# A change to a kernel

A Trainium2 kernel in raw Bass. Each change is traced through the code before it is run; then its result is given, and at the end why.

## The inputs

From the reference program:

~~~python
D_MODEL = 1024
BATCH = 1
SEQ = 256
DEPTH = 2
N_A = DEPTH // 2
N_B = DEPTH - N_A
N_META = 16
POOL_WINDOWS = (2, 4, 8, 16)
N_POOL_GROUPS = len(POOL_WINDOWS)
POOL_GROUP_DIM = D_MODEL // N_POOL_GROUPS
MAX_WINDOW = max(POOL_WINDOWS)
N_HEADS = 8
QK_NOPE_DIM = 128
QK_ROPE_DIM = 64
V_HEAD_DIM = 128
Q_LORA_RANK = 384
KV_LORA_RANK = 256
ROPE_THETA = 10000.0
ATTN_SCALE = (QK_NOPE_DIM + QK_ROPE_DIM) ** -0.5
Q_BLOCK = 128
N_EXPERT_GROUPS = 4
EXPERTS_PER_GROUP = 8
N_EXPERTS = N_EXPERT_GROUPS * EXPERTS_PER_GROUP
TOP_K_IN_GROUP = 2
D_EXPERT = 256
MOE_GROUP_ROWS = 256
RMS_EPS = 1e-6
NEG_INF = -1e30
D_FF = 2816
NORM_EPS = 1e-6
NSA_HEADS = 8
NSA_KV_HEADS = 2
NSA_GROUP = NSA_HEADS // NSA_KV_HEADS
NSA_HEAD_DIM = 64
CMP_BLOCK = 32
CMP_STRIDE = 16
SEL_BLOCK = 64
SEL_TOPK = 16
WINDOW = 512
FORCE_SCORE = 1e4
SSD_HEADS = 16
SSD_HEAD_DIM = 64
SSD_D_INNER = SSD_HEADS * SSD_HEAD_DIM
SSD_GROUPS = 2
SSD_STATE = 128
SSD_CONV = 4
SSD_CHUNK = 128
SSD_NORM_EPS = 1e-5
def setup_inputs(seed=0):
    out = dict(first_inputs(seed))
    for name, value in second_inputs(seed + 1).items():
        if name != "x":
            out[name + "_2"] = value
    return out
def setup_inputs(seed=0):
    import zlib
    import numpy as np
    out = dict(_drawn_inputs(seed))
    spreads = {}
    factors = {'b_q_norm': 3.362,
     'router_g_bias': 3.202,
     'a_cmp_pe_k_2': 191.128,
     'a_cmp_pe_v_2': 8.0,
     'c_w1_2': 8.0,
     'c_w2_2': 8.0,
     'c_ln_b_2': 5.739,
     'c_k_k_2': 7.438}
    for name, (base, spread) in spreads.items():
        noise = np.random.default_rng([zlib.crc32(name.encode()), seed]).standard_normal(out[name].shape)
        drawn = base * np.exp(spread * noise) if base else spread * noise
        out[name] = __import__('jax').numpy.asarray(drawn.astype(out[name].dtype))
    for name, factor in factors.items():
        out[name] = (out[name] * factor).astype(out[name].dtype)
    return out
~~~

## The kernel

This version passes the check below. Parts that the changes do not touch are left out, as marked.

~~~python
import math
from contextlib import ExitStack
import numpy as np
import concourse.bass as bass
from concourse import mybir
F32 = mybir.dt.float32
F32R = mybir.dt.float32r
ALU = mybir.AluOpType
ACT = mybir.ActivationFunctionType
AX = mybir.AxisListType.X
P = 128
D = 1024
KT = D // P
SEQ = 256
N_META = 16
L1 = SEQ + N_META
Q_TILES_1 = [(0, 128), (128, 128), (256, 16)]
# ... lines 18 to 24 left out
V_DIM = 128
# ... lines 26 to 58 left out
C_ID, C_ONE, C_CAUSAL, C_TRI, C_ROT, C_HEAD = 0, 128, 256, 384, 512, 640
# ... lines 60 to 259 left out
    def at(self, n):
        return self.sem, self.base + n
    def one(self):
        self.given += 1
        return self.sem, 1
# ... lines 265 to 269 left out
class Stream:
    def __init__(self, nc, ins):
        self.nc = nc
        self.W = nc.alloc_sbuf_tensor("w", [P, SLOTS, UNIT], F32)
        self.loaded = [nc.alloc_semaphore(f"unit_loaded_{s}") for s in range(SLOTS + EXTRA + BORROWED)]
        self.units, at = [], {}
# ... lines 276 to 289 left out
        self.slot, self.before, self.turn = [], [], []
# ... lines 291 to 308 left out
    def arrived(self, u):
        return self.loaded[self.slot[u]], 16 * self.turn[u]
    def buf(self, u):
        _, _, rows, n = self.units[u]
        if self.slot[u] < SLOTS:
            return self.W[0:rows, self.slot[u], 0:n]
        if self.slot[u] < SLOTS + EXTRA:
            return self.extra[self.slot[u] - SLOTS][0:rows, 0:n]
        return self.borrowed[self.slot[u] - SLOTS - EXTRA][0][0:rows, 0:n]
# ... lines 318 to 338 left out
class Core:
    def __init__(self, nc, ins):
# ... lines 341 to 345 left out
        with nc.sbuf_tensor("rs", [P, 2, L1], F32) as self.rs:
# ... lines 347 to 351 left out
        self.ps = nc.alloc_psum_tensor("ps", [P, 8, 512], F32)
# ... lines 353 to 357 left out
    def sig(self, name):
        if name not in self.signals:
            self.signals[name] = self.spare.pop() if self.spare else Signal(self.nc, name)
        return self.signals[name].begin()
# ... lines 362 to 369 left out
    def con(self, at, n=P):
        return self.cst[:, at:at + n]
    def col(self, name, i=0, n=1):
        at = VEC_AT[name] + i
# ... lines 374 to 378 left out
    def __init__(self, name, x, store, T=None, tiles=None, by="vector", after=None, onto=None, ready=None):
        self.ready = ready
        self.name, self.x, self.store, self.T, self.token_tiles, self.by, self.after, self.onto = name, x, store, T, tiles, by, after, onto
# ... lines 382 to 388 left out
class Linears:
    def __init__(self, K, group):
        self.K, self.group = K, group
        self.loads = [(g, b) for g in group for b in range(len(g.loads))]
    def run(self, before, banks=8):
        K, nc, S = self.K, self.K.nc, self.K.stream
        made = K.sig("lin_made")
        stored = {"vector": K.sig("lin_stored_v"), "scalar": K.sig("lin_stored_s")}
        units = [S.take(g.name, b) for g, b in self.loads]
        tiles = []
# ... lines 399 to 408 left out
        with nc.Block() as block:
# ... lines 410 to 413 left out
            def _(pe):
                before.tensor(pe)
                seen = set()
                for n, (i, (at, cw, tile)) in enumerate(tiles):
# ... lines 418 to 428 left out
                    for k in range(g.nk):
# ... lines 430 to 432 left out
                        if g.token_tiles:
                            t0, tn = g.token_tiles[tile]
# ... lines 435 to 460 left out
def pool_mixer(K):
    nc, I, S = K.nc, K.ins, K.stream
    gt = KT // POOL_G
    band_unit, w_unit = S.take("pool_band"), S.take("pool_w")
    with ExitStack() as ctx:
        def sb(name, shape):
            return ctx.enter_context(nc.sbuf_tensor(name, shape, F32))
# ... lines 468 to 477 left out
        head, tail, vec_in, given = K.sig("rows_head"), K.sig("rows_tail"), K.sig("vec_given"), K.sig("rows_given")
# ... lines 479 to 496 left out
        def _(pe):
            def mix(g):
                for m in range(gt):
                    f = g * gt + m
                    col = slice(f * P, (f + 1) * P)
# ... lines 502 to 547 left out
        def _(dve):
# ... lines 549 to 553 left out
            dve.wait_ge(*head.at(16))
# ... lines 555 to 559 left out
            dve.wait_ge(*S.arrived(band_unit))
# ... lines 561 to 565 left out
            def store(g):
                f = g * gt + 1
                dve.wait_ge(*mixed.at(f + 1))
                nc.vector.tensor_scalar(pooled[:, f], K.ps[:, f, 0:L1], K.col("a_norm", f), None, ALU.mult).then_inc(*stored_v.one())
# ... lines 570 to 590 left out
def moe(K, layer, gain):
    nc, S = K.nc, K.stream
    with ExitStack() as ctx:
        def sb(name, shape, dt=F32):
            return ctx.enter_context(nc.sbuf_tensor(f"{name}_{layer}", shape, dt))
        gate, pos = sb("gate", [P, 3, N_EXP]), sb("pos", [P, 3, N_EXP])
        count = sb("count", [1, 1], mybir.dt.int32)
        with nc.sbuf_tensor(f"x_all_{layer}", [P, KT + 1, L1], F32) as x_all:
# ... lines 599 to 609 left out
        S.borrowed = [(flat(K.sq), routing["squares_read"]), (flat(K.xn), xn_free.at(1))]
# ... lines 611 to 657 left out
        S.extra, S.borrowed = [], []
def route(K, layer, room, gain, small, gate, pos, count, x, counted, placed, priced, x_taken, xl_made):
# ... lines 660 to 676 left out
    def tensor(pe):
        pe.wait_ge(*S_.arrived(unit))
# ... lines 679 to 688 left out
        def turn(n):
            half, i = divmod(n, 3)
            t0, tn = Q_TILES_1[i]
# ... lines 692 to 696 left out
        for i, (t0, tn) in enumerate(Q_TILES_1):
# ... lines 698 to 700 left out
        for i, (t0, tn) in enumerate(Q_TILES_1):
# ... lines 702 to 706 left out
        for j, (t0, kn_) in enumerate(Q_TILES_1):
# ... lines 708 to 714 left out
    def scalar(act):
        def take(n):
            half, i = divmod(n, 3)
            tn = Q_TILES_1[i][1]
# ... lines 719 to 742 left out
    def vector(dve, choose_first, copy_first, copy_second, copy_last):
# ... lines 744 to 746 left out
        S = lambda a, b: small[:, :, a:b]
# ... lines 748 to 760 left out
        dve.wait_ge(*S_.arrived(unit))
        dve.wait_ge(*by_tokens.at(2))
        for i, (t0, tn) in enumerate(Q_TILES_1):
# ... lines 764 to 818 left out
def experts_in_slots(K, layer, ctx, xs, gate, pos, x, placed, x_taken, xl_made, xn_free, gu, dn, gu_done, dn_done):
    nc, S = K.nc, K.stream
    ET = D_EXP // P
    xh, xl, xr = x
    def sb(name, shape, dt=F32):
        return ctx.enter_context(nc.sbuf_tensor(f"{name}_{layer}", shape, dt))
# ... lines 825 to 837 left out
    def tensor(pe, first=False):
# ... lines 839 to 874 left out
        def gate_up(i, ks, ahead=False):
            for k in ks:
                pe.wait_ge(*S.arrived(gu[KT * i + k]))
                w = S.buf(gu[KT * i + k])
                for j in range(4):
                    R = slice(j * CAP, (j + 1) * CAP)
# ... lines 881 to 891 left out
        def down(i, halves=(0, 1), ks=range(ET)):
            pe.wait_ge(hidT_made.sem, i + 1)
            for half in halves:
                if i:
                    pe.wait_ge(y_split.sem, 2 * i - 1 + half)
                for k in ks:
                    u = dn[4 * i + 2 * half + k]
                    pe.wait_ge(*S.arrived(u))
                    for j in range(4):
                        R = slice(j * CAP, (j + 1) * CAP)
# ... lines 902 to 1078 left out
def experts_over_all(K, layer, ctx, small, room, x_all, xn_free, first_taken, gate, priced, gu, dn, gu_done, dn_done):
    nc, S = K.nc, K.stream
# ... lines 1081 to 1083 left out
    tiles = [flat(buf)[:, n * L1:(n + 1) * L1] for buf in room for n in range(flat(buf).shape[1] // L1)]
    hid, sil = [tiles[ET * j:ET * (j + 1)] for j in range(4)], tiles[4 * ET:5 * ET]
    sg = lambda name: Signal(nc, f"all_{name}_{layer}")
    turned, copied, gate_spread = sg("turned"), sg("copied"), sg("gate_spread")
# ... lines 1088 to 1091 left out
    def tensor(pe):
        pe.wait_ge(*priced.at(1))
        pe.wait_ge(first_taken.sem, 2)
        for i, (t0, tn) in enumerate(Q_TILES_1):
            nc.tensor.matmul(K.ps[:, 6, t0:t0 + tn], small[0:tn, i, 21:22].to_broadcast([tn, P]), K.cst[0:tn, C_ID:C_ID + tn], start=True, stop=True)
        for i, (t0, tn) in enumerate(Q_TILES_1):
            mm = nc.tensor.transpose(K.ps[0:N_EXP, 7, t0:t0 + tn], gate[0:tn, i], K.cst[0:tn, C_ID:C_ID + tn])
        mm.then_inc(turned.sem, 1)
        pe.wait_ge(copied.sem, KT)
        def gate_up(i, j):
# ... lines 1102 to 1106 left out
            for k in range(KT):
                pe.wait_ge(*S.arrived(gu[KT * i + k]))
# ... lines 1109 to 1117 left out
        for n, (i, half, j, m) in enumerate(downs):
# ... lines 1119 to 1124 left out
            for k in range(ET):
                u = dn[4 * i + 2 * half + k]
                pe.wait_ge(*S.arrived(u))
# ... lines 1128 to 1138 left out
    def vector(dve):
        dve.wait_ge(first_taken.sem, 2)
        dve.wait_ge(turned.sem, 1)
# ... lines 1142 to 1182 left out
def mla(K, slots):
    nc = K.nc
    with ExitStack() as ctx:
        oT = ctx.enter_context(nc.sbuf_tensor("mla_oT", [P, HEADS, L1], F32))
        with ExitStack() as early:
            passing = [early.enter_context(nc.sbuf_tensor(name, [P, k, L1], F32)) for name, k in (("mla_hq", KT), ("lat_c", 3), ("cq", 3))]
        def sb(label, shape):
            return ctx.enter_context(nc.sbuf_tensor(label, shape, F32R))
# ... lines 1191 to 1197 left out
def project_heads(K, oT, units, first_parts):
    foh, fol, l3h, l3l = first_parts
    nc, S = K.nc, K.stream
    n, half = KT // 2, slice(FIRST * 256, HEADS * 256)
    with ExitStack() as ctx:
        def sb(label, shape):
            return ctx.enter_context(nc.sbuf_tensor(label, shape, F32R))
# ... lines 1205 to 1209 left out
        pairs = [slice(0, 2), slice(2, 4)]
# ... lines 1211 to 1223 left out
        def _(act):
            def round_half(u):
                act.wait_ge(*S.arrived(units[u]))
                nc.scalar.copy(wh[:, u], S.buf(units[u])[:, half]).then_inc(*w_high.one())
            for pair in pairs:
                nc.scalar.copy(oh[:, pair], oT[:, FIRST + pair.start:FIRST + pair.stop]).then_inc(*x_high.one())
# ... lines 1230 to 1232 left out
        def _(dve):
            def store(m):
                dve.wait_ge(*made.at(m + 1))
                nc.vector.tensor_tensor(K.h[:, m], K.h[:, m], K.ps[:, MLA_BANK[m], 0:L1], ALU.add)
            for i, pair in enumerate(pairs):
                dve.wait_ge(*x_high.at(i + 1))
                nc.vector.tensor_tensor(ol[:, pair], oT[:, FIRST + pair.start:FIRST + pair.stop], oh[:, pair], ALU.subtract).then_inc(*x_split.one())
            for u in range(n):
                dve.wait_ge(*w_high.at(u + 1))
                nc.vector.tensor_tensor(wl[:, u], S.buf(units[u])[:, half], wh[:, u], ALU.subtract).then_inc(*w_split.one())
# ... lines 1243 to 1250 stand in the diff
    out = K.ps[:, MLA_BANK[m], 0:L1]
    for i, k in enumerate(heads):
        w = slice(i * 256 + m % 2 * P, i * 256 + (m % 2 + 1) * P)
        K.nc.tensor.matmul(out, high[:, w], oh[:, i], start=k == 0, stop=False)
        K.nc.tensor.matmul(out, high[:, w], ol[:, i], start=False, stop=False)
        last = K.nc.tensor.matmul(out, low[:, w], oh[:, i], start=False, stop=k == HEADS - 1)
# ... lines 1257 to 1263 stand in the diff
    blocks = [(0, 0), (1, 0), (1, 1)]
    tiles = [(0, what, i) for what, i in MLA_TILES] + [(p, what, i) for p in (1, 2, 3) for what, i in MLA_TILES_LATER]
    with ExitStack() as ctx:
        def sb(name, shape):
            return ctx.enter_context(nc.sbuf_tensor(name, shape, F32))
# ... lines 1269 to 1271 left out
        cn, cqn = sb("lat_cn", [P, 2, L1]), sb("cqn", [P, 3, L1])
        kn, qn, qr, kr = sb("mla_kn", [P, HEADS, L1]), sb("mla_qn", [P, HEADS, L1]), sb("mla_qr", [P, 4, L1]), sb("mla_kr", [P, L1])
        v = sb("mla_v", [P, 3, HEADS * V_DIM])
        turn, latr = sb("mla_turn", [P, L1]), sb("lat_root", [P, 2, L1])
        lsq = sb("lat_sq", [P, 3, L1])
        Sc, Pr, PT = sb("att_s", [P, 3, W]), sb("att_p", [P, 3, W]), sb("att_pt", [P, 2, W])
# ... lines 1278 to 1280 left out
        uv, uq = [S.take("uv", 0)], [S.take("uq", 0)]
        uv.append(S.take("uv", 1))
        uk = S.take("uk")
        uq.extend(S.take("uq", j) for j in range(1, 4))
        wo = [S.take("b_w_o", u) for u in range(KT // 2)]
# ... lines 1286 to 1291 stand in the diff
        q_made, qsq_made, q_summed, q_rooted, cqn_made = K.sig("q_made"), K.sig("qsq_made"), K.sig("q_summed"), K.sig("q_rooted"), K.sig("cqn_made")
        fill_made, fill_act, fill_dve, qr_made = K.sig("fill_made"), K.sig("fill_taken"), K.sig("fill_taken_v"), K.sig("qr_made")
        s_made, s_ready, e_made, p_ready = K.sig("s_made"), K.sig("s_ready"), K.sig("e_made"), K.sig("p_ready")
        t_made, t_taken, pv_made, o_taken = K.sig("t_made"), K.sig("t_taken"), K.sig("pv_made"), K.sig("o_taken")
        by_dve = [what == "qb" for _, what, _ in tiles]
# ... lines 1297 to 1303 stand in the diff
        S.free(dq[1], q_made.at(3))
        S.free(uk, fill_made.at(last_of[3]))
        for j in range(2):
            S.free(uv[j], fill_made.at(last_of[2 * j + 1]))
# ... lines 1308 to 1314 left out
        def _(pe):
            def down(unit_pair, m, x, bank):
                u, at, wide = unit_pair[m // 2], m % 2 * P, (256, P)[m // 2]
                pe.wait_ge(*S.arrived(u))
                for k in range(KT):
                    if x is hk and m == 0:
                        pe.wait_ge(*hk_made.at(k + 1))
                    mm = nc.tensor.matmul(K.ps[:, bank, 0:L1], S.buf(u)[:, k * wide + at:k * wide + at + P], x[:, k], start=k == 0, stop=k == KT - 1)
                return mm
            def fill(f):
                p, what, i = tiles[f]
                if f >= 2:
                    pe.wait_ge(*taken_at[f - 2])
                bank, h = 6 + f % 2, 2 * p + i
                if what == "kn":
                    pe.wait_ge(*S.arrived(uk))
                    for k in range(2):
                        mm = nc.tensor.matmul(K.ps[:, bank, 0:L1], S.buf(uk)[:, k * D + h * P:k * D + (h + 1) * P], cn[:, k], start=k == 0, stop=k == 1)
# ... lines 1333 to 1339 stand in the diff
                    pe.wait_ge(*taken_at[tiles.index((p, "qa", 0))])
                    mm = nc.tensor.matmul(K.ps[:, bank, 0:L1], K.con(C_ROT), qr[:, p], start=True, stop=True)
                else:
                    pe.wait_ge(*S.arrived(uq[p]))
                    at = {"qn": i * P, "qa": 2 * P}[what]
                    for k in range(3):
# ... lines 1346 to 1351 stand in the diff
            down(dkv, 1, hk, 1).then_inc(*c_made.one())
            pe.wait_ge(*sq_added.at(3))
# ... lines 1354 to 1358 left out
            nc.tensor.matmul(K.ps[:, 6, 0:L1], K.con(C_ONE), lsq[:, 0], start=True, stop=True).then_inc(*lat_summed.one())
# ... lines 1360 to 1365 left out
            fill(0)
            fill(1)
            pe.wait_ge(*qsq_made.at(1))
            nc.tensor.matmul(K.ps[:, 0, 0:L1], K.con(C_ONE), lsq[:, 0], start=True, stop=True).then_inc(*q_summed.one())
            for f in (2, 3, 4):
                fill(f)
            pe.wait_ge(*cqn_made.at(1))
            for f in range(5, 9):
                fill(f)
            for u in range(n + 2):
                if u < n and not (units[u][0] == "head" and units[u][1] % 2):
                    kind, i = units[u]
                    if u:
                        pe.wait_ge(*s_ready.at(u if kind == "head" else u - 1))
                    last = i // 2 if kind == "head" else 2 * i + 1
                    pe.wait_ge(*qr_made.at(last + 1))
                    pe.wait_ge(*fill_act.at(act_of[last]))
                    if kind == "head":
                        for t, lo, hi in parts:
                            for j in range(2):
                                nc.tensor.matmul(K.ps[:, (u + j) % 2, lo:hi], qn[:, i + j, t * P:(t + 1) * P], kn[:, i + j, 0:hi - lo], start=True, stop=False)
                            for j in range(2):
                                R = slice(j * ROPE, (j + 1) * ROPE)
                                mm = nc.tensor.matmul(K.ps[:, (u + j) % 2, lo:hi], qr[R, i // 2, t * P:(t + 1) * P], kr[R, 0:hi - lo], start=False, stop=True)
                                if t == 1 and j == 0:
                                    mm.then_inc(*s_made.one())
                    else:
                        for j in range(4):
                            nc.tensor.matmul(K.ps[32 * j:32 * j + 32, u % 2, 0:L1], qn[:, 4 * i + j, L1 - 32:], kn[:, 4 * i + j], start=True, stop=False,
                                             tile_position=(0, 32 * j))
                        for j in range(4):
                            R = slice(j % 2 * ROPE, (j % 2 + 1) * ROPE)
# ... lines 1398 to 1406 stand in the diff
                    pe.wait_ge(*taken_at[len(tiles) - 2])
                    first(0)
                    pe.wait_ge(*taken_at[len(tiles) - 1])
                    first(1)
                if u == 9:
                    pe.wait_ge(*w_split.at(2))
                    pe.wait_ge(*s_ready.at(9))
                    first(2)
# ... lines 1415 to 1417 left out
                if 1 <= u <= n:
                    w = u - 1
                    kind, i = units[w]
# ... lines 1421 to 1432 stand in the diff
                if u >= 2:
                    w = u - 2
                    kind, i = units[w]
                    pe.wait_ge(*t_taken.at(w + 1))
# ... lines 1437 to 1459 stand in the diff
                act.wait_ge(*summed.at(1))
                nc.scalar.activation(to, K.ps[:, bank, 0:L1], ACT.Sqrt, bias=K.eps[:, 0:1], scale=scale).then_inc(*made.one())
            def store(f):
                p, what, i = tiles[f]
                if by_dve[f]:
                    return
                act.wait_ge(*fill_made.at(f + 1))
# ... lines 1467 to 1473 stand in the diff
            for k in range(KT):
                nc.scalar.activation(K.sq[:, k], K.h[:, k], ACT.Square).then_inc(*sq_made.one())
            root(summed, 7, 1.0 / D, K.rs[:, 0], rooted)
            root(lat_summed, 6, 1.0 / KV_LORA, latr[:, 0], lat_rooted)
            store(0)
            store(1)
            root(q_summed, 0, 1.0 / Q_LORA, latr[:, 0], q_rooted)
            for f in range(2, 9):
                store(f)
            for u in range(n + 1):
                if u < n:
# ... lines 1485 to 1487 left out
                    for t, lo, hi in parts if units[u][0] == "head" else [(0, 0, L1)]:
                        last = nc.scalar.activation(Pr[:, u % 3, lo:hi], Sc[:, u % 3, lo:hi], ACT.Exp, bias=st[:, u % 4, t, 0:1],
                                                    accum_out=st[:, u % 4, t, 1:2])
# ... lines 1491 to 1497 stand in the diff
                    if w >= 2:
                        act.wait_ge(*pv_made.at(w - 1))
                    if units[w][0] == "head":
# ... lines 1501 to 1510 stand in the diff
                if u == 6:
                    act.wait_ge(*o_taken.at(5))
                    nc.scalar.copy(foh[:], oT[:, 0:FIRST]).then_inc(*o_high.one())
            act.wait_ge(*S.arrived(wo[3]))
            nc.scalar.copy(l3h[:], S.buf(wo[3])[:, 0:FIRST * 256]).then_inc(*w_high.one())
        @block.vector
        def _(dve):
# ... lines 1518 to 1521 left out
            def normed(dst, src, root_made, gain):
                dve.wait_ge(*root_made.at(1))
                do(vv.reciprocal(latr[:, 1], latr[:, 0]))
                for k in range(dst.shape[1]):
                    last = vv.scalar_tensor_tensor(out=dst[:, k], in0=src[:, k], scalar=K.col(gain, k), in1=latr[:, 1], op0=ALU.mult, op1=ALU.mult)
                return last
            def rotated(p):
                f = tiles.index((p, "qb", 0))
# ... lines 1530 to 1533 left out
                vv.tensor_tensor(qr[:, p], qr[:, p], turn[:], ALU.add).then_inc(*qr_made.one())
            def take_heads(w):
# ... lines 1536 to 1545 stand in the diff
                last = vv.tensor_scalar(hq[:, k], K.h[:, k], K.col("b_norm", k), None, ALU.mult)
            last.then_inc(*hq_made.one())
            vv.memset(st[:], 0.0)
# ... lines 1549 to 1553 left out
            for m in range(3):
                dve.wait_ge(*c_made.at(m + 1))
                link(dve, c_stored, vv.tensor_tensor(c[:, m], K.ps[:, m, 0:L1], rs, ALU.mult))
                if m < 2:
                    do(vv.tensor_tensor(lsq[:, m], c[:, m], c[:, m], ALU.mult))
                if m == 1:
                    vv.tensor_tensor(lsq[:, 0], lsq[:, 0], lsq[:, 1], ALU.add).then_inc(*csq_made.one())
            do(vv.tensor_tensor(kr[:], c[:, 2], cos, ALU.mult))
            normed(cn, c, lat_rooted, "kv_lat_norm").then_inc(*cn_made.one())
# ... lines 1563 to 1565 left out
            for m in range(3):
                dve.wait_ge(*q_made.at(m + 1))
                do(vv.tensor_tensor(cq[:, m], K.ps[:, 3 + m, 0:L1], rs, ALU.mult))
                last = vv.tensor_tensor(lsq[:, m], cq[:, m], cq[:, m], ALU.mult)
                if m:
                    do(last)
                    last = vv.tensor_tensor(lsq[:, 0], lsq[:, 0], lsq[:, m], ALU.add)
# ... lines 1573 to 1577 left out
            for u in range(n + 3):
                if u < n:
# ... lines 1580 to 1583 left out
                    if units[u][0] == "head":
                        vv.tensor_scalar(to[:, P:2 * P], ps[:, P:2 * P], MLA_SCALE, None, ALU.mult)
                        vv.scalar_tensor_tensor(out=to[:, 0:P], in0=ps[:, 0:P], scalar=MLA_SCALE, in1=causal, op0=ALU.mult, op1=ALU.add)
                        do(vv.scalar_tensor_tensor(out=to[:, 2 * P:W], in0=ps[:, 2 * P:W], scalar=MLA_SCALE, in1=causal, op0=ALU.mult, op1=ALU.add))
                        for t, lo, hi in parts:
                            last = vv.reduce_max(st[:, u % 4, t, 3:4], to[:, lo:hi], AX)
                    else:
                        vv.tensor_scalar(to[:, 0:2 * P], ps[:, 0:2 * P], MLA_SCALE, None, ALU.mult)
                        do(vv.scalar_tensor_tensor(out=to[:, 2 * P:L1], in0=ps[:, 2 * P:L1], scalar=MLA_SCALE, in1=K.con(C_TAIL, N_META),
                                                   op0=ALU.mult, op1=ALU.add))
# ... lines 1594 to 1601 stand in the diff
                    dve.wait_ge(*e_made.at(w + 1))
                    head = units[w][0] == "head"
                    wide = 2 if head else 1
                    do(vv.reciprocal(st[:, w % 4, 0:wide, 2:3], st[:, w % 4, 0:wide, 1:2]))
# ... lines 1606 to 1613 stand in the diff
                if u == 6:
                    take_heads(4)
                    dve.wait_ge(*o_high.at(1))
                    vv.tensor_tensor(fol[:], oT[:, 0:FIRST], foh[:], ALU.subtract).then_inc(*o_split.one())
# ... lines 1618 to 1621 left out
class PostNorm:
    def __init__(self, K, gain, factor, rows_at=4):
        self.K, self.gain, self.grow, self.rows_at = K, gain, factor ** -2, rows_at
        K.posts += 1
        sig = lambda name: K.sig(f"post_{name}_{K.posts % 2}")
        self.made, self.squared, self.inverse = sig("made"), sig("rooted"), sig("inverse")
        self.scaled_v, self.scaled_a, self.turned, self.updated = sig("scaled_v"), sig("scaled_a"), sig("turned"), sig("updated")
# ... lines 1629 to 1632 left out
    def bank(self, t):
# ... lines 1634 to 1636 left out
    def turn(self, pe, t):
        nc, K = self.K.nc, self.K
        pe.wait_ge(*self.scaled_v.at(t + 1))
        pe.wait_ge(*self.scaled_a.at(t + 1))
        for k in range(KT):
            mm = nc.tensor.transpose(self.turned_tile(k)[:, t * P:(t + 1) * P], self.y[:, t, k * P:(k + 1) * P], K.con(C_ID))
            if t == 1 and k % 2 == 1:
                mm.then_inc(*self.turned.one())
    def scalar(self, act):
        nc, K = self.K.nc, self.K
        eps = EPS.index(self.grow * 1e-6)
        for t in range(2):
            act.wait_ge(*self.made.at(t + 1))
            link(act, K.act_step, nc.scalar.activation(self.junk[:, t].rearrange("p (b n) -> p b n", b=2), self.bank(t), ACT.Square, accum_out=self.ss[:, 0, t:t + 1]))
# ... lines 1651 to 1653 left out
            nc.scalar.activation(self.y[:, t, 512:], self.bank(t)[:, 1], ACT.Copy, scale=self.ss[:, 2, t:t + 1]).then_inc(*self.scaled_a.one())
    def vector(self, dve):
        nc, K = self.K.nc, self.K
        for t in range(2):
# ... lines 1658 to 1660 left out
            nc.vector.tensor_scalar(self.y[:, t, 0:512], self.bank(t)[:, 0], self.ss[:, 2, t:t + 1], None, ALU.mult).then_inc(*self.scaled_v.one())
    def update(self, dve, k):
        nc, K = self.K.nc, self.K
        dve.wait_ge(*self.turned.at(k // 2 + 1))
# ... lines 1665 to 1668 left out
        self.K, self.post, self.free_at, self.eps = K, post, post.rows_at, 1e-6
# ... lines 1670 to 1691 left out
class AfterExperts:
    def __init__(self, K):
        self.K, self.free_at, self.eps = K, 0, 1e-12
# ... lines 1695 to 1709 left out
    def late_tensor(self, pe, added, bank):
        K, nc = self.K, self.K.nc
        pe.wait_ge(*added)
        pe.wait_ge(*self.added.at(3))
        nc.tensor.matmul(bank, K.con(C_ONE), self.sq[:, 0, 0:SEQ], start=True, stop=True).then_inc(*self.summed.one())
    def late_scalar(self, act, n, bank):
        K, nc = self.K, self.K.nc
        if 4 <= n < 4 + KT:
            nc.scalar.activation(self.sq[:, n - 4, 0:SEQ], self.src(n - 4), ACT.Square).then_inc(*self.squared.one())
        if n == len(FF_ORDER):
            act.wait_ge(*self.summed.at(1))
            nc.scalar.activation(K.rs[:, 0, 0:SEQ], bank, ACT.Sqrt, bias=K.eps[:, 0:1], scale=1.0 / D).then_inc(*self.rooted.one())
    def late_vector(self, dve, n):
        K, nc = self.K, self.K.nc
# ... lines 1724 to 1740 left out
        self.K, self.post, self.gain, self.X = K, post, gain, X
# ... lines 1742 to 1746 left out
        K, nc = self.K, self.K.nc
# ... lines 1748 to 1753 left out
        K, nc = self.K, self.K.nc
# ... lines 1755 to 1760 left out
        K, nc = self.K, self.K.nc
# ... lines 1762 to 1769 left out
        K, nc = self.K, self.K.nc
# ... lines 1771 to 1776 left out
def ffn(K, name, g_in, g_out, entry):
    nc, S = K.nc, K.stream
# ... lines 1779 to 1782 left out
    with ExitStack() as ctx:
        def sb(label, shape, dt=F32):
            return ctx.enter_context(nc.sbuf_tensor(f"{label}_{K.next()}", shape, dt))
# ... lines 1786 to 1803 left out
        last = len(FF_ORDER) - 1
        units = [S.take(f"{name}_{what}", i) for what, i in FF_ORDER]
# ... lines 1806 to 1890 left out
        def _(act):
            def round_unit(n, part=None):
                act.wait_ge(*S.arrived(units[n]))
# ... lines 1894 to 2000 left out
def nsa_ssd(K, post, gain, post_gain):
    nc = K.nc
    X = K.xn[:, :, 0:SEQ]
    with ExitStack() as outer:
        joined = outer.enter_context(nc.sbuf_tensor("joined", [P, 2, 512 + SSD_INNER], F32))
        with ExitStack() as ctx:
            def sb(name, shape):
                return ctx.enter_context(nc.sbuf_tensor(name, shape, F32))
# ... lines 2009 to 2011 left out
            with ExitStack() as inner:
# ... lines 2013 to 2017 left out
                def sbc(name, shape):
                    return chunks.enter_context(nc.sbuf_tensor(name, shape, F32))
# ... lines 2020 to 2026 left out
def project_tokens(K, post, gain, X, qkv, tv):
    nc, S = K.nc, K.stream
    parts, n_feat, wide, narrow = 4, 8, 256, len(AB_TOK) - 256
    rows, turned = post.rows_at, 4 - post.rows_at
    banks = [rows, rows + 1, rows + 2, rows + 3, turned + 1, turned + 2, turned + 3]
    bank = lambda n: banks[n % 7]
    total, by_token = K.ps[:, turned, 0:SEQ], K.ps[:, turned, SEQ:SEQ + 2]
    with ExitStack() as ctx:
        def sb(name, shape, dt=F32R):
            return ctx.enter_context(nc.sbuf_tensor(name, shape, dt))
# ... lines 2037 to 2125 left out
        def _(act):
            def high(n):
                if n >= parts:
                    act.wait_ge(*made.at(n - parts + 1))
                if n < n_feat:
                    act.wait_ge(*S.arrived(pieces[n][0]))
                    nc.scalar.copy(part(WH, n), pieces[n][1]).then_inc(*w_high.one())
                    return
                act.wait_ge(*S.arrived(tok[0]))
                act.wait_ge(*S.arrived(tok[1]))
# ... lines 2136 to 2160 left out
        def _(dve):
# ... lines 2162 to 2171 left out
            def store(m):
                dve.wait_ge(*made.at(m + 1))
                v.tensor_tensor(qkv[:, m], K.ps[:, bank(m), 0:SEQ], K.rs[:, 1, 0:SEQ], ALU.mult).then_inc(*stored.one())
# ... lines 2175 to 2205 left out
def branches(K, X, qkv, tv, xbc, z, cv, rows, dta, acs, joined, ahead):
    nc, S = K.nc, K.stream
# ... lines 2208 to 2210 left out
    row = rows[:, 0:3 * SSD_HEADS].rearrange("p (j h) -> p j h", j=3)
# ... lines 2212 to 2214 left out
    units = [(b, v, g) for b in range(2) for v in range(NSA_KV) for g in range(NSA_GROUP)]
    n = len(units)
    W = 3 * P
# ... lines 2218 to 2225 left out
    taken_at = {what: n + 1 for n, what in enumerate(w for w in in_turn if w != "decayed")}
    with ExitStack() as ctx:
        def sb(name, shape):
            return ctx.enter_context(nc.sbuf_tensor(name, shape, F32))
# ... lines 2230 to 2236 left out
        Sc, Pr, PT = sb("nsa_s", [P, 3, W]), sb("nsa_p", [P, 3, W]), sb("nsa_pt", [P, 2, W])
# ... lines 2238 to 2252 left out
        t_made, t_taken, pv_made, o_taken = K.sig("t_made"), K.sig("t_taken"), K.sig("pv_made"), K.sig("o_taken")
        fill_made, fill_taken = K.sig("fill_made"), K.sig("fill_taken")
# ... lines 2255 to 2267 left out
        def _(pe):
            def fill(i, ks=range(KT)):
                j, odd = divmod(i, 2)
                unit = xbc_units[j] if i < NT else z_units[j - NT // 2]
                if ks[0] == 0:
                    pe.wait_ge(*S.arrived(unit))
                    if i in (16, 18):
                        pe.wait_ge(*fill_taken.at(taken_at["turn_1" if i == 16 else "turn_b"]))
                    elif i == 17:
                        pe.wait_ge(*fill_taken.at(taken_at["turn_2"]))
                    elif i >= 2:
                        pe.wait_ge(*fill_taken.at(taken_at[f"fill_{i - 2}"]))
                for k in ks:
                    if i < NT:
                        w, x = S.buf(unit)[:, k * 256 + odd * P:k * 256 + (odd + 1) * P], X[:, k]
                    else:
                        w, x = X[:, k, odd * P:(odd + 1) * P], S.buf(unit)[:, k * 256:(k + 1) * 256]
                    mm = nc.tensor.matmul(K.ps[:, 6 + odd, 0:SEQ], w, x, start=k == 0, stop=k == KT - 1)
                if ks[-1] == KT - 1:
                    mm.then_inc(*fill_made.one())
# ... lines 2288 to 2293 left out
            def decayed_products():
                pe.wait_ge(*fill_taken.at(taken_at["fill_15"]))
# ... lines 2296 to 2300 left out
            def turn_b():
                pe.wait_ge(*fill_taken.at(taken_at["turn_3"]))
# ... lines 2303 to 2331 left out
            def compress_in():
# ... lines 2333 to 2336 left out
                for l in range(CMP_BLOCK):
                    for v in range(2):
                        for j in range(2):
                            R = slice(64 * v, 64 * v + 64)
# ... lines 2341 to 2394 left out
            for u in range(n + 2):
                if u < n:
                    b, v, g = units[u]
                    R = slice(64 * v, 64 * v + 64)
# ... lines 2399 to 2425 left out
        def _(act):
            def store(i):
                j, odd = divmod(i, 2)
                act.wait_ge(*fill_made.at(made_at[f"fill_{i}"]))
                to = xbc[:, i] if i < NT else z[:, odd, (j - NT // 2) * 256:(j - NT // 2 + 1) * 256]
                nc.scalar.copy(to, K.ps[:, 6 + odd, 0:SEQ]).then_inc(*fill_taken.one())
# ... lines 2432 to 2616 left out
def ssd_chunks(K, cv, z, dta, acs, ahead, chunks, row, normw, joined, name, gain):
    nc, S = K.nc, K.stream
# ... lines 2619 to 2622 left out
    units = [(c, g, q) for c in range(2) for g in range(SSD_GROUPS) for q in range(2)]
    n = len(units)
    with ExitStack() as ctx:
        def sb(name, shape):
            return ctx.enter_context(nc.sbuf_tensor(name, shape, F32))
        def rounded(label, shape):
            return ctx.enter_context(nc.sbuf_tensor(f"{label}_{K.next()}", shape, F32R))
# ... lines 2630 to 2652 left out
        turned = lambda m: K.ps[:, 4 + (m + 2) % 4, :].rearrange("p (j t) -> p j t", j=2)
# ... lines 2654 to 2859 left out
    nc, S = K.nc, K.stream
# ... lines 2861 to 2897 left out
def rwkv_factors(K, norm, r, k, sg, a, kk, ar, cl, low, mix_v, mix_r):
    nc, S = K.nc, K.stream
# ... lines 2900 to 2904 left out
    with ExitStack() as ctx:
# ... lines 2906 to 2920 left out
        taken_at = [(taken_v if by_dve[n] else taken_a).at(by_dve[0:n + 1].count(by_dve[n])) for n in range(len(RW_TILES))]
# ... lines 2922 to 2933 left out
        def _(pe):
            def product(what, m):
# ... lines 2936 to 2939 left out
                if what in "wa":
                    j = "wa".index(what)
                    R = slice(64 * j, 64 * j + 64)
# ... lines 2943 to 3102 left out
def rwkv_inverse(K, bt, kt, rk, kend, ar, bp, kp, sc, mix_v, v, g, wv, rows, kv, turned, nv, room, room2):
    nc, S = K.nc, K.stream
    bend = K.sq[:, :, 0:SEQ]
    with ExitStack() as ctx:
# ... lines 3107 to 3128 left out
        def _(pe):
            def by_values(n):
                j, b = NV_ORDER[n]
                for c in (2 * b, 2 * b + 1):
                    pe.wait_ge(*v_taken.at(c + 1))
                    for g in range(4):
                        at = c % 2 * QW + g * HD
                        for q in range(4):
                            R = quad(q)
                            mm = nc.tensor.matmul(K.ps[R, nv_bank(n), at:at + HD], sc[R, 4 * c + g, 2 + j], v[R, c, g * HD:(g + 1) * HD], start=True, stop=True)
                mm.then_inc(*nv_made.one())
            def to_state(chunks):
                for c in chunks:
                    for g in range(4):
                        h, par = divmod(g, 2)
                        at = c % 4 * P + h * HD
                        for q in range(4):
                            R = quad(q)
# ... lines 3147 to 3191 left out
            def to_quads(c):
# ... lines 3193 to 3195 left out
                R = quad(c % 4)
# ... lines 3197 to 3317 left out
def rwkv_chunks(K, ar, cl, bp, kv, sc, tm, nv, y, room, room2):
    nc = K.nc
    with ExitStack() as ctx:
        S, Sd = (room2[:, j * KT * HD:(j + 1) * KT * HD].rearrange("p (f i) -> p f i", i=HD) for j in range(2))
        W, SA = room[:, 0:QW], room[:, QW:2 * QW]
# ... lines 3323 to 3400 left out
def rwkv_output(K, y, low, g, rows, tmp, name, gain):
    nc, S = K.nc, K.stream
    half_c, half_n = N_RC // 2, 2 * N_RC
    with ExitStack() as ctx:
# ... lines 3405 to 3414 left out
        units = [S.take(name, u) for u in range(KT // 2)]
# ... lines 3416 to 3423 left out
        bank = lambda m: K.ps[:, 6 + m if m < 2 else m - 2]
        tokens = lambda feat, m: feat[:, :, 2 * RC * m:2 * RC * (m + 1)]
        turned = lambda m: bank(m).rearrange("p (j t) -> p j t", j=KT)
# ... lines 3427 to 3576 left out
    K = Core(nc, ins)
# ... lines 3578 to 3608 left out
~~~

## The check

Each version is built for the chip and then run in the instruction-level simulator with its race detector on. The run must end, and the outputs must be finite and agree with the reference within bounds. A version can fail by a data race, a semaphore race, a deadlock, NaN or inf, wrong values, a read of memory that it has not written, or a refusal by the build. The simulator fills memory that was never written with NaN and refuses most reads of bytes that still belong to an earlier tile.

## Change 1, to the kernel above

~~~diff
--- before.py
+++ after.py
@@ -1243,8 +1243,9 @@
             for m in range(KT):
                 store(m)
 MLA_TILES = [("kn", 0), ("kn", 1), ("v", 0), ("v", 1), ("v", 2), ("qa", 0), ("qn", 0), ("qn", 1), ("qb", 0)]
-MLA_TILES_LATER = MLA_TILES[5:6] + MLA_TILES[0:2] + MLA_TILES[8:] + MLA_TILES[6:8] + MLA_TILES[2:5]
-MLA_STEPS = {0: (1, 0, 5), 1: (1, 5, 9), 2: (2, 0, 3), 3: (2, 3, 6), 4: (2, 6, 9), 5: (3, 0, 3), 6: (3, 3, 6), 7: (3, 6, 9)}
+MLA_TILES_LATER = MLA_TILES[5:6] + MLA_TILES[0:2] + MLA_TILES[8:] + MLA_TILES[6:8] + MLA_TILES[2:4]
+MLA_STEPS = {0: (1, 0, 5), 1: (1, 5, 8), 2: (2, 0, 3), 3: (2, 3, 6), 4: (2, 6, 8), 5: (3, 0, 3), 6: (3, 3, 6), 7: (3, 6, 8)}
+MLA_STEPS = {u: (p, *(len(MLA_TILES) + (p - 1) * len(MLA_TILES_LATER) + f for f in at)) for u, (p, *at) in MLA_STEPS.items()}
 FIRST = HEADS // 2
 MLA_BANK = (6, 7, 0, 1, 2, 3, 4, 5)
 def add_heads(K, m, heads, high, low, oh, ol):
@@ -1257,7 +1258,8 @@
     return last
 def mla_heads(K, oT, passing, first_parts):
     nc, S = K.nc, K.stream
-    units = [("head", h) for h in range(4)] + [("tail", 0)] + [("head", h) for h in range(4, 8)] + [("tail", 1)]
+    units = [("head", 0), ("head", 1), ("tail", 0)] + [("head", h) for h in range(2, 8)] + [("tail", 1)]
+    tails = [units.index(("tail", i)) for i in range(2)]
     n = len(units)
     W = 3 * P
     parts = [(0, 0, P), (1, P, W)]
@@ -1286,6 +1288,7 @@
         woh, wol = ctx.enter_context(nc.sbuf_tensor("w_o_first_h", [P, 3, FIRST * 256], F32R)), ctx.enter_context(nc.sbuf_tensor("w_o_first_l", [P, 3, FIRST * 256], F32R))
         o_high, o_split, w_high, w_split = K.sig("x_high"), K.sig("x_split"), K.sig("w_high"), K.sig("w_split")
         sq_added = K.sig("squares_added")
+        tail_copied, tail_turned = K.sig("tail_copied"), K.sig("tail_turned")
         hk_made, hq_made, sq_made, summed, rooted = K.sig("hk_made"), K.sig("hq_made"), K.sig("squared"), K.sig("summed"), K.sig("rooted")
         c_made, c_stored, csq_made, lat_summed, lat_rooted = K.sig("c_made"), K.sig("c_stored"), K.sig("csq_made"), K.sig("lat_summed"), K.sig("lat_rooted")
         rot_made, kr_made, cn_made = K.sig("rot_made"), K.sig("kr_made"), K.sig("cn_made")
@@ -1297,7 +1300,7 @@
         taken_at = [(fill_dve if by_dve[f] else fill_act).at(by_dve[0:f + 1].count(by_dve[f])) for f in range(len(tiles))]
         last_of = [max(f for f, t in enumerate(tiles) if t[0] == p) + 1 for p in range(4)]
         act_of = [by_dve[0:last_of[p]].count(False) for p in range(4)]
-        act_of[3] -= 3
+        act_of[3] -= 2
         S.free(dkv[0], c_made.at(2))
         S.free(dkv[1], c_made.at(3))
         S.free(dq[0], q_made.at(2))
@@ -1333,7 +1336,14 @@
                 elif what == "v":
                     t0, tn = Q_TILES_1[i]
                     pe.wait_ge(*S.arrived(uv[p // 2]))
-                    for k in range(2):
+                    if i == 2:
+                        pe.wait_ge(*S.arrived(uv[1]))
+                        for k in range(2):
+                            for j in range(4):
+                                at = k * 512 + j % 2 * 256
+                                mm = nc.tensor.matmul(K.ps[32 * j:32 * j + tn, bank, 0:256], cn[:, k, t0:], S.buf(uv[j // 2])[:, at:at + 256],
+                                                      start=k == 0, stop=k == 1, tile_position=(0, 32 * j))
+                    for k in range(2 if i < 2 else 0):
                         at = k * 512 + p % 2 * 256
                         mm = nc.tensor.matmul(K.ps[0:tn, bank, 0:256], cn[:, k, t0:t0 + tn], S.buf(uv[p // 2])[:, at:at + 256], start=k == 0, stop=k == 1)
                 elif what == "qb":
@@ -1346,6 +1356,9 @@
                         w = slice(k * UQ_WIDE + at, k * UQ_WIDE + at + P)
                         mm = nc.tensor.matmul(K.ps[:, bank, 0:L1], S.buf(uq[p])[:, w], cqn[:, k], start=k == 0, stop=k == 2)
                 mm.then_inc(*fill_made.one())
+            def turn_tail(i):
+                pe.wait_ge(*tail_copied.at(i + 1))
+                nc.tensor.transpose(K.ps[:, 4 + tails[i] % 2, V_DIM:2 * V_DIM], lsq[:, i, 0:V_DIM], K.con(C_ID)).then_inc(*tail_turned.one())
             def first(m):
                 add_heads(K, m, range(FIRST), woh[:, m // 2], wol[:, m // 2], foh, fol)
             down(dkv, 0, hk, 0).then_inc(*c_made.one())
@@ -1398,9 +1411,11 @@
                             mm = nc.tensor.matmul(K.ps[32 * j:32 * j + 32, u % 2, 0:L1], qr[R, 2 * i + j // 2, L1 - 32:], kr[R], start=False, stop=True,
                                                   tile_position=(j % 2 * ROPE, 32 * j))
                     mm.then_inc(*s_made.one())
+                if u == tails[0] + 3:
+                    turn_tail(0)
                 p, lo, hi = MLA_STEPS.get(u, (0, 0, 0))
                 for f in range(lo, min(hi, lo + 3)):
-                    fill(9 * p + f)
+                    fill(f)
                 if u == 8:
                     pe.wait_ge(*o_split.at(1))
                     pe.wait_ge(*w_split.at(1))
@@ -1421,12 +1436,14 @@
                     pe.wait_ge(*p_ready.at(w + 1))
                     if w >= 2:
                         pe.wait_ge(*t_taken.at(w - 1))
-                    for j in range(3):
-                        cols = P if kind == "head" or j < 2 else N_META
-                        mm = nc.tensor.transpose(K.ps[0:cols, 2 + w % 2, j * P:(j + 1) * P], Pr[:, w % 3, j * P:j * P + cols], K.con(C_ID))
+                    for j in range(3 if kind == "head" else 2):
+                        mm = nc.tensor.transpose(K.ps[:, 2 + w % 2, j * P:(j + 1) * P], Pr[:, w % 3, j * P:(j + 1) * P], K.con(C_ID))
+                    for at in (64 * i, 64 * i + 32) if kind == "tail" else ():
+                        mm = nc.tensor.matmul(K.ps[at:at + N_META, 2 + w % 2, 2 * P:W], Pr[:, w % 3, 2 * P:L1], K.con(C_ID), start=True, stop=True,
+                                              tile_position=(0, at))
                     mm.then_inc(*t_made.one())
                 for f in range(lo + 3, hi):
-                    fill(9 * p + f)
+                    fill(f)
                 if u == 10:
                     pe.wait_ge(*w_split.at(3))
                     pe.wait_ge(*t_taken.at(9))
@@ -1437,23 +1454,25 @@
                     if w >= 2:
                         pe.wait_ge(*o_taken.at(w - 1))
                     if w == n - 3:
-                        pe.wait_ge(*fill_act.at(act_of[3] + 3))
+                        pe.wait_ge(*fill_act.at(act_of[3] + 2))
                     if kind == "head":
                         for j, (t, kt) in enumerate(blocks):
                             mm = nc.tensor.matmul(K.ps[:, 4 + w % 2, t * P:(t + 1) * P], v[:, kt, i * V_DIM:(i + 1) * V_DIM], PT[:, w % 2, j * P:(j + 1) * P],
                                                   start=kt == 0, stop=kt == t)
                     else:
-                        for j in range(4):
-                            h = 4 * i + j
-                            for kt, (t0, tn) in enumerate(Q_TILES_1):
-                                at = kt * P + 32 * j + N_META
-                                mm = nc.tensor.matmul(K.ps[:, 4 + w % 2, j * N_META:(j + 1) * N_META], v[0:tn, kt, h * V_DIM:(h + 1) * V_DIM],
-                                                      PT[0:tn, w % 2, at:at + N_META], start=kt == 0, stop=kt == 2)
+                        for kt in range(3):
+                            for j in range(4):
+                                h, at = 4 * i + j, kt * P + 32 * j
+                                row = h // 2 * 32 if kt == 2 else 0
+                                R, col = slice(row, row + Q_TILES_1[kt][1]), (h % 2 if kt == 2 else h) * V_DIM
+                                mm = nc.tensor.matmul(K.ps[32 * j:32 * j + 32, 4 + w % 2, 0:V_DIM], PT[R, w % 2, at:at + 32], v[R, kt, col:col + V_DIM],
+                                                      start=kt == 0, stop=kt == 2, tile_position=(row, 32 * j))
                     mm.then_inc(*pv_made.one())
                 if u == 10:
                     first(4)
                 if u == 11:
                     first(5)
+                    turn_tail(1)
         @block.scalar
         def _(act):
             def root(summed, bank, scale, to, made):
@@ -1467,7 +1486,10 @@
                 bank, h = 6 + f % 2, 2 * p + i
                 if what == "v":
                     tn = Q_TILES_1[i][1]
-                    last = nc.scalar.copy(v[0:tn, i, 256 * p:256 * p + 256], K.ps[0:tn, bank, 0:256])
+                    for at in range(0, P, 32) if i == 2 else ():
+                        last = nc.scalar.copy(v[at:at + tn, i, 0:256], K.ps[at:at + tn, bank, 0:256])
+                    if i < 2:
+                        last = nc.scalar.copy(v[:, i, 256 * p:256 * p + 256], K.ps[:, bank, 0:256])
                 else:
                     last = nc.scalar.copy(qr[:, p] if what == "qa" else {"kn": kn, "qn": qn}[what][:, h], K.ps[:, bank, 0:L1])
                 last.then_inc(*fill_act.one())
@@ -1491,7 +1513,7 @@
                     last.then_inc(*e_made.one())
                 p, lo, hi = MLA_STEPS.get(u, (0, 0, 0))
                 for f in range(lo, min(hi, lo + 3)):
-                    store(9 * p + f)
+                    store(f)
                 if u >= 1:
                     w = u - 1
                     act.wait_ge(*t_made.at(w + 1))
@@ -1501,10 +1523,11 @@
                         last = nc.scalar.copy(PT[:, w % 2], K.ps[:, 2 + w % 2, 0:W])
                     else:
                         nc.scalar.copy(PT[:, w % 2, 0:2 * P], K.ps[:, 2 + w % 2, 0:2 * P])
-                        last = nc.scalar.copy(PT[0:N_META, w % 2, 2 * P:W], K.ps[0:N_META, 2 + w % 2, 2 * P:W])
+                        for at in (64 * units[w][1], 64 * units[w][1] + 32):
+                            last = nc.scalar.copy(PT[at:at + N_META, w % 2, 2 * P:W], K.ps[at:at + N_META, 2 + w % 2, 2 * P:W])
                     last.then_inc(*t_taken.one())
                 for f in range(lo + 3, hi):
-                    store(9 * p + f)
+                    store(f)
                 if u in (2, 3, 4):
                     act.wait_ge(*S.arrived(wo[u - 2]))
                     nc.scalar.copy(woh[:, u - 2], S.buf(wo[u - 2])[:, 0:FIRST * 256]).then_inc(*w_high.one())
@@ -1536,10 +1559,13 @@
                 kind, i = units[w]
                 dve.wait_ge(*pv_made.at(w + 1))
                 if kind == "head":
-                    last = vv.tensor_copy(oT[:, i, 0:SEQ], K.ps[:, 4 + w % 2, 0:SEQ])
+                    vv.tensor_copy(oT[:, i, 0:SEQ], K.ps[:, 4 + w % 2, 0:SEQ]).then_inc(*o_taken.one())
                 else:
-                    last = vv.tensor_copy(oT[:, 4 * i:4 * i + 4, SEQ:L1], K.ps[:, 4 + w % 2, 0:4 * N_META].rearrange("p (h t) -> p h t", h=4))
-                last.then_inc(*o_taken.one())
+                    vv.tensor_copy(lsq[:, i, 0:V_DIM], K.ps[:, 4 + w % 2, 0:V_DIM]).then_inc(*tail_copied.one())
+            def take_tail(i):
+                dve.wait_ge(*tail_turned.at(i + 1))
+                turned = K.ps[:, 4 + tails[i] % 2, V_DIM:2 * V_DIM].rearrange("p (h t) -> p h t", h=4)
+                vv.tensor_copy(oT[:, 4 * i:4 * i + 4, SEQ:L1], turned[:, :, N_META:]).then_inc(*o_taken.one())
             for k in range(KT):
                 vv.tensor_scalar(hk[:, k], K.h[:, k], K.col("kv_norm", k), None, ALU.mult).then_inc(*hk_made.one())
             for k in range(KT):
@@ -1594,8 +1620,10 @@
                         last = vv.reduce_max(st[:, u % 4, 0, 3:4], to[:, 0:L1], AX)
                     do(last)
                     vv.tensor_scalar(st[:, u % 4, :, 0:1], st[:, u % 4, :, 3:4], -1.0, None, ALU.mult).then_inc(*s_ready.one())
+                if u == tails[0] + 3:
+                    take_tail(0)
                 p, lo, hi = MLA_STEPS.get(u, (0, 0, 0))
-                if p and lo <= MLA_TILES_LATER.index(("qb", 0)) < hi:
+                if p and lo <= tiles.index((p, "qb", 0)) < hi:
                     rotated(p)
                 if 1 <= u <= n:
                     w = u - 1
@@ -1606,8 +1634,12 @@
                     for t, lo, hi in parts if head else [(0, 0, L1)]:
                         last = vv.tensor_scalar(Pr[:, w % 3, lo:hi], Pr[:, w % 3, lo:hi], st[:, w % 4, t, 2:3], None, ALU.mult)
                     last.then_inc(*p_ready.one())
-                if u >= 3 and u != 7:
+                if u == tails[0] + 2:
+                    take_heads(tails[0])
+                if u >= 3 and u - 3 not in (tails[0], 4):
                     take_heads(u - 3)
+                if u == tails[1] + 3:
+                    take_tail(1)
                 if u in (3, 4, 5):
                     dve.wait_ge(*w_high.at(u - 2))
                     vv.tensor_tensor(wol[:, u - 3], S.buf(wo[u - 3])[:, 0:FIRST * 256], woh[:, u - 3], ALU.subtract).then_inc(*w_split.one())
~~~

### Trace

1. The diff, hunk by hunk.
 - Tile lists: `MLA_TILES_LATER` loses `("v", 2)`; `MLA_STEPS` becomes absolute indices.
 - `units` reorders: tail 0 moves to index 2; `tails` is added.
 - Two new signals, `tail_copied` and `tail_turned`; `act_of[3] -= 2`.
 - PE `fill`: `("v", 2)` makes four 16-row products at partitions 0/32/64/96 of one bank.
 - PE: `turn_tail` transposes `lsq[:, i]` into bank 4 + tails[i] % 2, columns 128:256.
 - PE unit loop: absolute `fill(f)`, tail transposes at partitions 64i and 64i+32, tail value products in four column tiles.
 - ACT: `store` of the v tail, PT tail rows.
 - DVE: `take_heads` for a tail copies to `lsq`; `take_tail` writes `oT`; order of the takes.

2. Tile counts. Pair 0 has 9 tiles. `MLA_TILES_LATER` is qa, kn0, kn1, qb, qn0, qn1, v0, v1, which is 8. The total is 9 + 24 = 33, indices 0 to 32. Steps become u=0: 9–13, u=1: 14–16, u=2: 17–19, u=3: 20–22, u=4: 23–24, u=5: 25–27, u=6: 28–30, u=7: 31–32. Every tile is covered once. Before, the total was 36.

3. Counts from those. `last_of` is 9, 17, 25, 33; with one qb per pair, `act_of` is 8, 15, 22, 29, and the last becomes 27. Tiles 31 and 32 are v0 and v1 of pair 3, so 27 covers all of pair 3's q and k. `rotated` runs at u=0 (tile 12), u=3 (tile 20) and u=6 (tile 28), before heads 2, 4 and 6 need `qr_made` at u=2/3, 5 and 7. The wait `act_of[3] + 2` is 29, all stores. These agree.

4. Score banks under the new order: h0, h1, t0, h2, h3, h4, h5, h6, h7, t1. Heads 0/1 go to banks 0/1. Tail 0 at u=2 uses bank 0 after `s_ready.at(1)`, which unit 0 gave. Heads 2/3 at u=3 use banks 1/0 after `s_ready.at(3)`. Heads 4/5 start at u=5 with `at(5)`, heads 6/7 at u=7 with `at(7)`, tail 1 at u=9 on bank 1 with `at(8)`. Each bank is read before rewriting.

5. Fill banks: `bank = 6 + f % 2`, guarded by `taken_at[f - 2]`, consistent for any numbering. What about consumers of banks 6 and 7 after the last fill? With 33 tiles, tile 31 uses 6 + 1 = 7 and tile 32 uses 6 + 0 = 6. In the 36-tile list, tile 34 used 6 and tile 35 used 7. The parity has flipped.

6. The code at u=8 is unchanged:
 `pe.wait_ge(*taken_at[len(tiles) - 2])`, `first(0)`, `pe.wait_ge(*taken_at[len(tiles) - 1])`, `first(1)`.
 `first(0)` calls `add_heads` with `MLA_BANK[0]`, which is 6; `first(1)` writes bank 7. So `first(0)` waits for tile 31, bank 7: `fill_act.at(28)`. Bank 6 holds tile 32, read by ACT in `nc.scalar.copy(v[:, i, 256 * p:256 * p + 256], K.ps[:, bank, 0:256])` and signalled only as `fill_act` 29. `first(0)` writes `K.ps[:, 6, 0:272]` with start=True, overlapping columns 0:256 of that read.

7. Does another wait order them? ACT issues `store(31)`, `store(32)` at its u=7, after that unit's exponentials, and only then copies PT for w=6, giving `t_taken` 7. PE before `first(0)`: at u=7, after `fill(32)`, it waits `p_ready.at(7)`, `t_taken.at(5)`, then for w=5 `t_taken.at(6)` and `o_taken.at(4)`. At u=8, unit 8 is head 7, odd, so its score block is skipped; `MLA_STEPS` has no 8. Then `o_split.at(1)` and `w_split.at(1)`.
 `t_taken` 6 comes from ACT's u=6. `o_split` follows `o_high`, ACT's u=6 copy of `foh`. `p_ready` 7 follows `e_made` 7, the exponentials of unit 6. All precede ACT's u=7 stores. `w_split` 1 is from DVE u=3. So the only wait reaching u=7 is `fill_act` 28, raised by store 31, one instruction too early. After it PE may write bank 6 while ACT copies tile 32 or has not begun. The Trainium skill's PSUM page says a TensorE write and a ScalarE read on one bank and quadrant at once is a collision, and the hardware does not arbitrate. Nothing orders this pair.

8. The v tail. `fill(4)` writes 16 rows in each of four quadrants; product j takes `uv[j // 2]` and columns j % 2 × 256, so quadrant j holds pair j. `start=k == 0` clears per quadrant, so the four groups do not disturb each other under the skill's rule. Both units' arrival is waited. ACT copies rows 32j to 32j+15. The tail product reads row `h // 2 * 32`, column `h % 2 * 128`: the same place.

9. Tail PT rows. Tail i puts 16 rows at 64i and 64i+32; heads 4i..4i+3 have `h // 2 * 32` equal to 64i or 64i+32. Written rows match read rows. Output quadrant is 32j for head j, with `tile_position=(row, 32 * j)` matching operand starts. Products of different row tiles that follow each other go to different quadrants, and along one head's kt sequence different row tiles also differ in tiling mode (128 rows, then 16).

10. Take order. DVE u=4 runs `take_heads(2)` (no `o_taken`), then `take_heads(1)` giving 2; u=5 `take_tail(0)` gives 3; u=6 gives 4 and 5. PE needs `o_taken` 1 at u=4, 2 at u=5, 3 at u=6, 4 at u=7. `pv_made.at(3)` at DVE u=4 needs only `o_taken` 1. `turn_tail(0)` on PE u=5 needs `tail_copied` 1 from DVE u=4. No cycle appears. `foh` waits `o_taken.at(5)`, which covers units 0 to 4, so the first four heads and tail 0 are complete. At the end, DVE u=12 copies tail 1, PE's `turn_tail(1)` at u=11 follows the products, and `take_tail(1)` finishes. Bank 5 is not used by `first(4)` or `first(5)` (banks 2 and 3).

11. Operand legality: the new transposes and copies are 128 wide or start at 32-partition multiples; DVE and ACT read PSUM in float32. `lsq[:, 0:2]` is last read by the q sum, whose result `cqn` precedes the unit loop. Nothing here is refused on the printed lines.

12. Ranking. The one fault is the flipped parity: an odd number of tiles leaves `first(0)` writing bank 6 against the ACT copy of tile 32, with only tile 31's store awaited. The missing order holds on every schedule, so a race detector should report it whether or not the values suffer. The forecast is a data race on PSUM bank 6.

Verdict before the run: it fails with a data race (chance of passing: 4 in 100).

### Result

The version failed with a data race.

~~~text
PsumBankConflict: PSUM bank conflict (core 0): PE WRITE(ps) and the earlier Activation READ(ps) both use PSUM bank 6, partitions 0-31, and nothing orders them: the earlier instruction is Activation instruction #163 and engine PE is only synchronized with Activation instructions through #162.
Prior Instruction I-6357 : ACT TensorCopy wait:S[fill_made]>=33 out=[dt.float32@mla_v_set+1792:[[3072, 128], [1, 256]]] in=[dt.float32@ps_set+3072:[[4096, 128], [1, 256]]]  update:S[fill_taken]++1
Current Instruction I-6090 :  PE Matmult wait:S[fill_taken]>=28 out=[dt.float32@ps_set+3072:[[4096, 128], [1, 272]]] in=[dt.float32r@mla_first_oh_set:[[1088, 128], [1, 272]], dt.float32r@w_o_first_h_set:[[3072, 128], [1, 128]]] start_tensor_calc=True stop_tensor_calc=False tile_size=(128, 128) tile_position=(0, 0) 
~~~

## Trying a fix

Steps 5 to 7 found this. The `PE Matmult` waiting for `fill_taken` 28 is `first(0)` on bank 6; the Activation copy waiting for `fill_made` 33 is `store(32)`. A repair can pair each bank with the last tile in it: 31 frees bank 7, 32 frees bank 6. Exchanging the two calls does so.

~~~diff
--- before.py
+++ after.py
@@ -1421,7 +1421,7 @@
                     pe.wait_ge(*w_split.at(1))
                     pe.wait_ge(*taken_at[len(tiles) - 2])
+                    first(1)
+                    pe.wait_ge(*taken_at[len(tiles) - 1])
                     first(0)
-                    pe.wait_ge(*taken_at[len(tiles) - 1])
-                    first(1)
                 if u == 9:
                     pe.wait_ge(*w_split.at(2))
~~~

`first(1)` writes bank 7 after store 31, and `first(0)` writes bank 6 after store 32. Neither call raises a semaphore, both use weight unit 0, and their outputs are separate banks, so no count or sum changes. The waits keep their order, and both stores precede ACT's wait for `t_made` 7, so no cycle is added. The remaining risk is a fault in the tail products or in left-out lines that the conflict hid. Chance of passing: 87 in 100.

The patched version passed the check.

The run confirms that `first(1)` after count 28 and `first(0)` after count 29 leave no conflict in the simulator; the patched version was not run on a chip. This cures the fault: each call waits for the store that empties its own bank, and no wait is added. The change is kept whole. What is given up is only the old order of the two calls. The printed lines show no other place to mend.

## Why change 1 failed

The rule that decides the case is that two engines on one PSUM bank and quadrant must be ordered, which the message checks and the Trainium skill's PSUM page states; the hardware does not arbitrate.

Before the change the even number of tiles protected these lines: `len(tiles) - 2` was a tile in bank 6, the bank that `first(0)` writes, and `len(tiles) - 1` one in bank 7.

A chip would be open to a collision error, or to v values overwritten before the copy; not run.

The trace in hindsight. The forecast was right, and steps 5 to 7 decided it. The message bears out their last point, that no other wait on PE reaches ACT's stores at its u=7. Recounted: 33 tiles, `act_of` 8, 15, 22 and 27, `o_taken` 5 after DVE's u=6. The pass of the patched version agrees, in the simulator, with what steps 8 to 11 found on the v tail, the PT rows, the order of takes and the operands. The trace named no second fault.

To carry over. When a change alters the number of tiles that alternate between two PSUM banks, recompute which bank each of the last tiles uses, and check that every later wait written relative to the end of the list still covers the last read of the bank about to be reused.
